# A change to a kernel

A Trainium2 kernel in Tile. Each change is traced through the code before it is run; then its result is given, and at the end why.

## The inputs

From the reference program:

~~~python
D_MODEL = 1024
BATCH = 1
SEQ = 1024
DEPTH = 1
PLE_DIM = 256
CONV_DIM = D_MODEL
CONV_K = 3
RET_HEADS = 8
RET_DK = D_MODEL // 16
RET_DV = 2 * RET_DK
QK_W = RET_HEADS * RET_DK
V_W = RET_HEADS * RET_DV
RET_CHUNK = 128
ROPE_BASE = 10000.0
N_GROUPS = 4
EXPERTS_PER_GROUP = 8
N_EXPERTS = N_GROUPS * EXPERTS_PER_GROUP
TOP_K_IN_GROUP = 2
D_EXPERT = D_MODEL // 2
MOE_BLOCK = 128
EPS = 1e-6
W_IN_WIDTHS = (CONV_DIM, CONV_DIM, CONV_DIM, QK_W, QK_W, V_W, V_W, D_MODEL, D_MODEL)
W_IN_TOTAL = sum(W_IN_WIDTHS)
kernel_name = 'hybrid_conv_retention_hmoe'
_drawn_inputs = setup_inputs
def setup_inputs(seed: int = 0) -> dict:
    key = jax.random.key(seed)
    ks = jax.random.split(key, 24)
    f32 = jnp.float32
    def nrm(k, shape, scale):
        return jax.random.normal(k, shape, f32) * scale
    def gain(k, shape):
        return 1.0 + 0.02 * jax.random.normal(k, shape, f32)
    L = DEPTH
    return {
        'x': nrm(ks[0], (BATCH, SEQ, D_MODEL), 1.0),
        'p': nrm(ks[1], (DEPTH, BATCH, SEQ, PLE_DIM), 1.0),
        'g_mix': gain(ks[2], (L, D_MODEL)),
        'w_in': nrm(ks[3], (L, D_MODEL, W_IN_TOTAL), D_MODEL ** -0.5),
        'conv_w': nrm(ks[4], (L, CONV_K, CONV_DIM), CONV_K ** -0.5),
        'g_ret': gain(ks[5], (L, V_W)),
        'w_out_conv': nrm(ks[6], (L, CONV_DIM, D_MODEL), CONV_DIM ** -0.5),
        'w_out_ret': nrm(ks[7], (L, V_W, D_MODEL), V_W ** -0.5),
        'w_o': nrm(ks[8], (L, D_MODEL, D_MODEL), D_MODEL ** -0.5),
        'g_moe': gain(ks[9], (L, D_MODEL)),
        'w_rg': nrm(ks[10], (L, D_MODEL, N_GROUPS), D_MODEL ** -0.5),
        'b_rg': nrm(ks[11], (L, N_GROUPS), 0.01),
        'w_re': nrm(ks[12], (L, D_MODEL, N_EXPERTS), D_MODEL ** -0.5),
        'b_re': nrm(ks[13], (L, N_EXPERTS), 0.01),
        'w_exp_gate': nrm(ks[14], (L, N_EXPERTS, D_MODEL, D_EXPERT), D_MODEL ** -0.5),
        'w_exp_up': nrm(ks[15], (L, N_EXPERTS, D_MODEL, D_EXPERT), D_MODEL ** -0.5),
        'w_exp_down': nrm(ks[16], (L, N_EXPERTS, D_EXPERT, D_MODEL), D_EXPERT ** -0.5),
        'g_ple_in': gain(ks[17], (L, D_MODEL)),
        'w_ple_gate': nrm(ks[18], (L, D_MODEL, D_MODEL), D_MODEL ** -0.5),
        'w_ple_proj': nrm(ks[19], (L, PLE_DIM, D_MODEL), PLE_DIM ** -0.5),
        'g_ple_post': gain(ks[20], (L, D_MODEL)),
        'g_final': gain(ks[21], (D_MODEL,)),
    }
def setup_inputs(seed=0):
    import zlib
    import numpy as np
    out = dict(_drawn_inputs(seed))
    spreads = {}
    factors = {'g_ret': 4.861,
     'b_rg': 19.622,
     'b_re': 12.433,
     'g_ple_in': 22.902,
     'g_ple_post': 23.034,
     'g_final': 7.538,
     'g_moe': 3.354}
    for name, (base, spread) in spreads.items():
        noise = np.random.default_rng([zlib.crc32(name.encode()), seed]).standard_normal(out[name].shape)
        drawn = base * np.exp(spread * noise) if base else spread * noise
        out[name] = __import__('jax').numpy.asarray(drawn.astype(out[name].dtype))
    for name, factor in factors.items():
        out[name] = (out[name] * factor).astype(out[name].dtype)
    return out
~~~

## The kernel

This version passes the check below. Parts that the changes do not touch are left out, as marked.

~~~python
from contextlib import ExitStack
import numpy as np
import concourse.bass as bass
import concourse.tile as tile
from concourse import mybir
from concourse.bass import ds
from concourse._compat import with_exitstack
F32 = mybir.dt.float32
F32R = mybir.dt.float32r
BF = mybir.dt.bfloat16
I32 = mybir.dt.int32
AF = mybir.ActivationFunctionType
OP = mybir.AluOpType
AX = mybir.AxisListType
PSUM = bass.MemoryType.PSUM
DRAM = bass.MemoryType.DRAM
S, D, NH, DK, DV = 1024, 1024, 8, 64, 128
NG, EG, NE, DE, PD = 4, 8, 32, 512, 256
HT = 512
EPS = 1e-6
OOB = 5000.0
CAP = 96
NX = 24
C_ID, C_TRI, C_ONE, C_IOTA = 0, 128, 256, 384
C_TOK, C_REV4, C_REV8, C_MH, C_IOX, C_KC, C_ALL = 512, 528, 532, 540, 541, 565, 576
C_CAUS, C_QD, C_KD, C_G, C_MIX = 576, 704, 1216, 1224, 1228
C_CS, C_N = 1228, 2252
# ... lines 28 to 41 left out
    lg = np.log1p(-np.exp2(-5.0 - np.arange(NH, dtype=np.float64)))
# ... lines 43 to 56 left out
def tile_kernel(ctx, tc, cst, x, p, g_mix, w_in, conv_w, g_ret, w_out_conv, w_out_ret, w_o, g_moe,
# ... lines 58 to 60 left out
    V, A, P, T, Y = nc.vector, nc.scalar, nc.gpsimd, nc.tensor, nc.sync
# ... lines 62 to 64 left out
    w_ple_gate, w_ple_proj = w_ple_gate[0], w_ple_proj[0]
    w_exp_gate, w_exp_up, w_exp_down = w_exp_gate[0], w_exp_up[0], w_exp_down[0]
    def row_bcast(src, n):
        return bass.AP(tensor=src.tensor, offset=src.offset, ap=[[0, 128], [1, n]])
    cons = ctx.enter_context(tc.tile_pool(name="cons", bufs=1, side="left"))
    big = ctx.enter_context(tc.tile_pool(name="big", bufs=8, side="left"))
    dram = ctx.enter_context(tc.tile_pool(name="dram", bufs=1, space=DRAM))
    wst = ExitStack()
    wp = wst.enter_context(tc.tile_pool(name="wp", bufs=3, side="left", reuse_waits="tile"))
    dst = ExitStack()
    wk = dst.enter_context(tc.tile_pool(name="wk", bufs=2, side="right", reuse_waits="tile"))
    ps = dst.enter_context(tc.tile_pool(name="ps", bufs=1, space=PSUM, reuse_waits="tile"))
    def bt(name, dt=F32R):
        return big.tile([128, 4096], dt, name=name, tag="big", bufs=8)
    def w2k(name, dt=F32):
        return wk.tile([128, 512], dt, name=name, tag="w2k", bufs=7)
    def w4k(name, dt=F32):
        return wk.tile([128, 1024], dt, name=name, tag="w4k", bufs=2)
    def acc(name):
        return ps.tile([128, 512], F32, name=name, tag="acc", bufs=3)
    def trp(name):
        return ps.tile([128, 4, 128], F32, name=name, tag="tr", bufs=1)
    cs = cons.tile([128, C_ALL], F32, name="cs")
    Y.dma_start(out=cs, in_=cst[:, 0:C_ALL])
    cm = wk.tile([128, C_MIX - C_ALL], F32, name="cm", bufs=1)
    Y.dma_start(out=cm, in_=cst[:, C_ALL:C_MIX])
    ident = cs[:, C_ID:C_ID + 128]
# ... lines 92 to 101 left out
    mh = cs[:, C_MH:C_MH + 1]
    iox = cs[:, C_IOX:C_IOX + NX]
    kcap = cs[:, C_KC:C_KC + 10]
    vr = wk.tile([48, 128], F32, name="vr", bufs=1)
    Y.dma_start(out=vr[0:8], in_=g_mix.rearrange("o (a b) -> (o a) b", b=128))
    Y.dma_start(out=vr[8:16], in_=g_ret.rearrange("o (a b) -> (o a) b", b=128))
    Y.dma_start(out=vr[16:40], in_=conv_w[0].rearrange("k (a b) -> (k a) b", b=128))
    Y.dma_start(out=vr[40:48], in_=g_ple_in.rearrange("o (a b) -> (o a) b", b=128))
    vt = cons.tile([128, 48], F32, name="vt")
# ... lines 111 to 114 left out
    wr = cons.tile([128, 8, 36], F32, name="wr")
    Y.dma_start(out=wr[:, :, 0:4], in_=w_rg[0].rearrange("(p k) n -> p k n", k=8))
    Y.dma_start(out=wr[:, :, 4:36], in_=w_re[0].rearrange("(p k) n -> p k n", k=8))
    br = cons.tile([128, 36], F32, name="br")
    Y.dma_start(out=br[:, 0:4], in_=row_bcast(b_rg, 4))
    Y.dma_start(out=br[:, 4:36], in_=row_bcast(b_re, 32))
    state = wk.tile([128, 4, 256], F32, name="state", bufs=1)
    V.memset(state, 0.0)
    carry = wk.tile([128, 8, 2], F32, name="carry", bufs=1)
    V.memset(carry, 0.0)
    rwt = cons.tile([128, 8, 2], F32, name="rwt")
    asg = cons.tile([128, 2, 8, 32], F32, name="asg")
    asum = wk.tile([128, 8, 32], F32, name="asum", bufs=1)
    rank = cons.tile([128, 2, 8], F32, name="rank")
    lst = cons.tile([CAP, 32], F32, name="lst")
    x2d = dram.tile([S, D], F32, name="x2d")
    h2d = dram.tile([S, D], F32, name="h2d")
    yd = dram.tile([2 * S, D], F32, name="yd")
    pled = dram.tile([S, D], F32, name="pled")
    def split(src, hi, lo):
        A.activation(hi, src, AF.Copy)
        V.tensor_tensor(lo, src, hi, op=OP.subtract)
    def mm3(o, lh, ll, rh, rl, start, stop, skip=False):
        T.matmul(o, lh, rh, start=start, stop=False, skip_group_check=skip)
        T.matmul(o, lh, rl, start=False, stop=False, skip_group_check=skip)
        T.matmul(o, ll, rh, start=False, stop=stop, skip_group_check=skip)
    def wchunk(src, k0, nk, c0, nn, name):
        raw = wp.tile([128, 1024], F32, name=name + "r", tag="raw", bufs=2)
        hl = wp.tile([128, 2, 1024], F32R, name=name + "s", tag="hl", bufs=3)
        Y.dma_start(out=raw.rearrange("p (k n) -> p k n", k=nk),
                    in_=src[k0 * 128:(k0 + nk) * 128, c0:c0 + nn].rearrange("(k p) n -> p k n", p=128))
        split(raw, hl[:, 0], hl[:, 1])
        return hl.rearrange("p s (k n) -> p s k n", k=nk)
    def rstd(ss, n, name):
        m = wk.tile([128, 8], F32, name=name, tag="sm", bufs=4)
        w = ss.shape[-1]
        V.tensor_scalar(m[:, :w], ss, 1.0 / n, EPS, op0=OP.mult, op1=OP.add)
        P.tensor_tensor(m[:, :w], m[:, :w], mh.to_broadcast([128, w]), op=OP.pow)
        return m[:, :w]
    def sumsq(src, name, pool=wk):
        s = pool.tile([128, 8], F32, name=name, tag="sm", bufs=4)
        j = pool.tile([128, 1024], BF, name=name + "j", tag="w2k", bufs=7)
        A.activation(j, src, AF.Square, accum_out=s[:, 0:1])
        return s[:, 0:1]
    def norm_T(hf):
        hh, hl_ = bt("hh"), bt("hl")
        hv = hh.rearrange("p (k t) -> p k t", k=8)
        lv = hl_.rearrange("p (k t) -> p k t", k=8)
        for t in range(4):
            xt = w4k("xt")
            Y.dma_start(out=xt, in_=x[(hf * 4 + t) * 128:(hf * 4 + t + 1) * 128])
            rs = rstd(sumsq(xt, "xss"), D, "xrs")
            V.tensor_scalar(xt, xt, rs, None, op0=OP.mult)
            for g in range(2):
                pt = trp("xtp")
                for j in range(4):
                    k = g * 4 + j
                    T.transpose(pt[:, j], xt[:, k * 128:(k + 1) * 128], ident)
                ht = w2k("ht")
                h4 = ht.rearrange("p (a b) -> p a b", a=4)
                V.tensor_tensor(h4, pt, gmix[:, g * 4:g * 4 + 4, None].to_broadcast([128, 4, 128]), op=OP.mult)
                sl = (slice(None), slice(g * 4, g * 4 + 4), slice(t * 128, (t + 1) * 128))
                split(h4, hv[sl], lv[sl])
        return hv, lv
    def fm(o, wc, f, hv, lv):
        for k in range(8):
            mm3(o, wc[:, 0, k, f * 128:(f + 1) * 128], wc[:, 1, k, f * 128:(f + 1) * 128], hv[:, k], lv[:, k],
                k == 0, k == 7)
    def qkv(hf, hv, lv):
        qk = bt("qk", F32).rearrange("p (s t n) -> p s t n", s=2, t=4)
        vv = bt("vv", F32).rearrange("p (t n) -> p t n", t=4)
        rt = wk.tile([128, 4, 2, 64], F32, name="rt", bufs=1)
        Y.dma_start(out=rt.rearrange("p t s d -> p (t s d)"),
                    in_=cst[:, C_CS + hf * 512:C_CS + hf * 512 + 512])
        cosT, sinT = rt[:, :, 0], rt[:, :, 1]
        for cc in range(8):
# ... lines 191 to 227 left out
    def retention(hf, c, qk, vv, oT):
# ... lines 229 to 241 left out
        sm = []
        for par in range(2):
            sp = ps.tile([128, 4, 128], F32, name="sp", tag="S", bufs=2)
# ... lines 245 to 248 left out
            V.tensor_tensor(sb, sp, caus[:, None, :].to_broadcast([128, 4, 128]), op=OP.mult)
            sm.append(sb)
        for b in range(2):
            op = ps.tile([128, 4, 128], F32, name="op", tag="o", bufs=1)
# ... lines 253 to 263 left out
            o_sb = w2k("osb").rearrange("p (a b) -> p a b", a=4)
            A.activation(o_sb, op, AF.Copy)
            sq = w2k("osq").rearrange("p (a b) -> p a b", a=4)
            A.activation(sq, op, AF.Square)
            ss = wk.tile([128, 8], F32, name="oss", tag="sm", bufs=4)
            V.tensor_reduce(ss[:, 0:4], sq, axis=AX.X, op=OP.add)
            rs = rstd(ss[:, 0:4], DV, "ors")
            V.tensor_tensor(o_sb, o_sb, rs[:, :, None].to_broadcast([128, 4, 128]), op=OP.mult)
            pt = trp("otp")
            for j in range(4):
                T.transpose(pt[:, j], o_sb[:, j], ident)
            A.activation(oT[:, 4 * b:4 * b + 4, c * 128:(c + 1) * 128], pt, AF.Copy)
        if last:
            return
        kv = ps.tile([128, 4, 128], F32, name="kv", tag="kv", bufs=1)
# ... lines 279 to 283 left out
        for par in range(2):
            r = slice(par * 64, par * 64 + 64)
            sv = state[r, :, par * 128:par * 128 + 128]
            V.tensor_tensor(sv, sv, kv[r], op=OP.add)
            V.tensor_tensor(sv, sv, Gd[r, :, None].to_broadcast([64, 4, 128]), op=OP.mult)
    def conv_ft(f, wu, wc_, wb, j, hv, lv, zh, zl):
        u = acc("u")
        fm(u, wu, j, hv, lv)
        us = w2k("us")
        A.activation(us, u, AF.Copy)
        c = acc("c")
        fm(c, wc_, j, hv, lv)
        cu = wk.tile([128, 514], F32, name="cu", tag="cu", bufs=2)
        P.tensor_copy(cu[:, 0:2], carry[:, f])
        V.tensor_tensor(cu[:, 2:514], c, us, op=OP.mult)
        P.tensor_copy(carry[:, f], cu[:, 512:514])
        cv = w2k("cv")
        V.tensor_scalar(cv, cu[:, 0:512], cw[:, f:f + 1], None, op0=OP.mult)
        V.scalar_tensor_tensor(cv, cu[:, 1:513], cw[:, 8 + f:9 + f], cv, op0=OP.mult, op1=OP.add)
        V.scalar_tensor_tensor(cv, cu[:, 2:514], cw[:, 16 + f:17 + f], cv, op0=OP.mult, op1=OP.add)
        b = acc("b")
        fm(b, wb, j, hv, lv)
        V.tensor_tensor(cv, b, cv, op=OP.mult)
        split(cv, zh[:, f], zl[:, f])
    def sg_ft(f, ws, hv, lv, oT, rh, rl):
        s = acc("s")
        fm(s, ws, 0, hv, lv)
        sig = w2k("sig")
        A.activation(sig, s, AF.Sigmoid)
        V.scalar_tensor_tensor(sig, s, gret[:, f:f + 1], sig, op0=OP.mult, op1=OP.mult)
        V.tensor_tensor(sig, sig, oT[:, f], op=OP.mult)
        split(sig, rh[:, f], rl[:, f])
    def mix_ft(f, hv, lv, zh, zl, rh, rl, mhv, mlv):
        tt = []
        for mcol, ysrc, ah, al in ((7168, w_out_ret, rh, rl), (6144, w_out_conv, zh, zl)):
# ... lines 319 to 326 left out
        V.tensor_tensor(tt[0], tt[0], tt[1], op=OP.add)
        split(tt[0], mhv[:, f], mlv[:, f])
    def out_proj(hf, mhv, mlv):
        x2 = bt("x2", F32).rearrange("p (t n) -> p t n", t=4)
        Y.dma_start(out=x2, in_=x[hf * 512:(hf + 1) * 512].rearrange("(t p) n -> p t n", p=128))
        for cc in range(4):
            a = [acc("oa"), acc("ob")]
            for kh in range(2):
                wc = wchunk(w_o, kh * 4, 4, cc * 256, 256, "wo")
                for t in range(4):
                    for k in range(4):
                        kk = kh * 4 + k
                        mm3(a[t // 2][:, (t % 2) * 256:(t % 2) * 256 + 256],
                            mhv[:, kk, t * 128:(t + 1) * 128], mlv[:, kk, t * 128:(t + 1) * 128],
                            wc[:, 0, k], wc[:, 1, k], kk == 0 and t % 2 == 0, kk == 7, True)
            for b in range(2):
                sl = x2[:, b * 2:b * 2 + 2, cc * 256:(cc + 1) * 256]
                V.tensor_tensor(sl, a[b].rearrange("p (t n) -> p t n", t=2), sl, op=OP.add)
        return x2
    def router(hf, x2, gm):
        lg = wk.tile([128, 4, 36], F32, name="lg", bufs=1)
        for t in range(4):
            gt = hf * 4 + t
            Y.dma_start(out=x2d[gt * 128:(gt + 1) * 128], in_=x2[:, t])
            rs = rstd(sumsq(x2[:, t], "x2s"), D, "x2r")
            h2 = w4k("h2")
            V.scalar_tensor_tensor(h2, x2[:, t], rs, gm, op0=OP.mult, op1=OP.mult)
            Y.dma_start(out=h2d[gt * 128:(gt + 1) * 128], in_=h2)
            h2v = h2.rearrange("p (a k) -> p k a", k=8)
            hTs = []
            for g in range(2):
                pt = trp("h2p")
                for j in range(4):
                    T.transpose(pt[:, j], h2v[:, g * 4 + j], ident)
                hT = w2k("h2T").rearrange("p (a b) -> p a b", a=4)
                A.activation(hT, pt, AF.Copy)
                hTs.append(hT)
            lp = ps.tile([128, 512], F32, name="lp", tag="kv", bufs=1)
            for k in range(8):
                T.matmul(lp[:, 0:36], hTs[k // 4][:, k % 4], wr[:, k], start=k == 0, stop=k == 7)
            V.tensor_tensor(lg[:, t], lp[:, 0:36], br, op=OP.add)
        def sm(shape, name):
            return wk.tile([128] + shape, F32, name=name, bufs=1)
# ... lines 370 to 372 left out
        V.tensor_reduce(gx, gl, axis=AX.X, op=OP.max)
        dg, g1, t1 = sm([4, 4], "dg"), sm([4, 4], "g1"), sm([4], "t1")
        V.tensor_tensor(dg, gl, gx[:, :, None].to_broadcast([128, 4, 4]), op=OP.subtract)
        V.tensor_scalar(g1, dg, 0.0, None, op0=OP.is_ge)
        V.tensor_tensor(g1, g1, rev4[:, None, :].to_broadcast([128, 4, 4]), op=OP.mult)
        V.tensor_reduce(t1, g1, axis=AX.X, op=OP.max)
        V.tensor_tensor(g1, g1, t1[:, :, None].to_broadcast([128, 4, 4]), op=OP.is_equal)
        el = sm([4, 4, 8], "el")
        V.tensor_tensor(el, lg[:, :, 4:36].rearrange("p t (g e) -> p t g e", g=4),
                        g1[:, :, :, None].to_broadcast([128, 4, 4, 8]), op=OP.mult)
        ei = sm([4, 8], "ei")
# ... lines 384 to 398 left out
        rp = ps.tile([128, 16, 32], F32, name="rp", tag="kv", bufs=1)
        for t in range(4):
            gt = hf * 4 + t
            for u in range(gt + 1):
                T.matmul(rp[:, t], ones if u < gt else tri, asum[:, u], start=u == 0, stop=u == gt)
        rsel = sm([2, 4, 32], "rsel")
        for s in range(2):
            V.tensor_tensor(rsel[:, s], asg[:, s, h4], rp[:, 0:4], op=OP.mult)
        V.tensor_reduce(rank[:, :, h4], rsel, axis=AX.X, op=OP.add)
        lp2 = ps.tile([128, 512], F32, name="lp2", tag="kv", bufs=1)
# ... lines 409 to 424 left out
        V.tensor_reduce(gw, dg, axis=AX.X, op=OP.add)
# ... lines 426 to 428 left out
        V.tensor_scalar(dn, e2, 1.0, None, op0=OP.add)
        V.tensor_tensor(dn, dn, gw, op=OP.mult)
        V.reciprocal(rwt[:, h4, 0], dn)
        V.tensor_tensor(rwt[:, h4, 1], rwt[:, h4, 0], e2, op=OP.mult)
    ple = {}
    def ple_load():
        raw, rows = bt("pr", F32), bt("prow", F32)
        Y.dma_start(out=raw[:, 0:2048].rearrange("p (t n) -> p t n", t=8),
                    in_=p.rearrange("(t p) n -> p t n", p=128))
        Y.dma_start(out=raw[:, 2048:4096].rearrange("p (k n) -> p k n", k=2),
                    in_=w_ple_proj.rearrange("(k p) n -> p k n", p=128))
        Y.dma_start(out=rows[:, 0:1024], in_=row_bcast(g_ple_post, 1024))
        ple.update(raw=raw, rows=rows)
    def ple_rest():
        raw, rows = ple["raw"], ple["rows"]
        hi, lo = bt("ph"), bt("pl")
        split(raw[:, 2048:4096], hi[:, 2048:4096], lo[:, 2048:4096])
        pv = raw[:, 0:2048].rearrange("p (t n) -> p t n", t=8)
        for k in range(2):
            for g in range(2):
                pt = trp("pTp")
                for j in range(4):
                    T.transpose(pt[:, j], pv[:, g * 4 + j, k * 128:(k + 1) * 128], ident)
                c0 = k * 1024 + g * 512
                split(pt.rearrange("p a b -> p (a b)"), hi[:, c0:c0 + 512], lo[:, c0:c0 + 512])
        for t in range(8):
            a = [acc("pa"), acc("pb")]
            s = wk.tile([128, 8], F32, name="pss", tag="sm", bufs=4)
            for b in range(2):
                for k in range(2):
                    l0, r0 = k * 1024 + t * 128, 2048 + k * 1024 + b * 512
                    mm3(a[b], hi[:, l0:l0 + 128], lo[:, l0:l0 + 128], hi[:, r0:r0 + 512], lo[:, r0:r0 + 512],
                        k == 0, k == 1)
                j = w2k("pj", BF)
                A.activation(j[:, 0:512], a[b], AF.Square, accum_out=s[:, b:b + 1])
            V.tensor_tensor(s[:, 2:3], s[:, 0:1], s[:, 1:2], op=OP.add)
            rs = rstd(s[:, 2:3], D, "prs")
            po = w4k("po")
            for b in range(2):
                V.scalar_tensor_tensor(po[:, b * 512:(b + 1) * 512], a[b], rs, rows[:, b * 512:(b + 1) * 512],
                                       op0=OP.mult, op1=OP.mult)
            Y.dma_start(out=pled[t * 128:(t + 1) * 128], in_=po)
    wsrc = {0: (w_exp_gate, 8), 1: (w_exp_up, 8), 2: (w_exp_down, 4)}
    def wview(e, w):
        src, k = wsrc[w]
        return src[e].rearrange("(p k) n -> p (k n)", k=k)
    def prefetch0():
        r = []
        for w in range(2):
            raw = bt("raw0", F32)
            Y.dma_start(out=raw, in_=wview(0, w))
            r.append(raw)
        return r
    hT = norm_T(0)
    late = None
    for hf in range(2):
        hv, lv = hT
        qk, vv = qkv(hf, hv, lv)
        if late is not None:
            router(0, *late)
        oT = bt("oT", F32).rearrange("p (f t) -> p f t", f=8)
        zh, zl = (bt(n).rearrange("p (f t) -> p f t", f=8) for n in ("zh", "zl"))
        for c in range(4):
            retention(hf, c, qk, vv, oT)
            for f in (2 * c, 2 * c + 1):
                wu = wchunk(w_in, 0, 8, f * 128, 128, "wu")
# ... lines 495 to 500 left out
        mhv, mlv = (bt(n).rearrange("p (f t) -> p f t", f=8) for n in ("mh", "ml"))
# ... lines 502 to 505 left out
        gm = w4k("gm")
        Y.dma_start(out=gm, in_=row_bcast(g_moe, 1024))
        x2 = out_proj(hf, mhv, mlv)
        late = (x2, gm)
    ple_load()
    pre = prefetch0()
    router(1, *late)
    ple_rest()
    if 'x2' in dbg:
        for t in range(8):
            xx = w4k("xx")
            Y.dma_start(out=xx, in_=x2d[t * 128:(t + 1) * 128])
            Y.dma_start(out=dbg['x2'][t * 128:(t + 1) * 128], in_=xx)
        Y.dma_start(out=dbg['lst'], in_=lst)
        Y.dma_start(out=dbg['rwt'], in_=rwt)
        Y.dma_start(out=dbg['rank'], in_=rank)
    fl = cons.tile([128, 16], F32, name="fl")
    bid = cons.tile([128, 16], F32, name="bid")
    pos = cons.tile([128, 16], F32, name="pos")
    ebt = cons.tile([128, NX], F32, name="ebt")
    nxi = cons.tile([128, 1], I32, name="nxi")
    def extra_blocks():
        def sm(shape, name):
            t = w2k(name)[0:shape[0], 0:int(np.prod(shape[1:]))]
            return t.rearrange("p (a b) -> p a b", a=shape[1]) if len(shape) == 3 else t
# ... lines 531 to 535 left out
        V.tensor_reduce(fl, cmp_, axis=AX.X, op=OP.add)
        V.scalar_tensor_tensor(pos, fl, -float(CAP), rk, op0=OP.mult, op1=OP.add)
        cp = ps.tile([128, 512], F32, name="xp0", tag="kv", bufs=1)
# ... lines 539 to 545 left out
        V.tensor_reduce(ex, c7, axis=AX.X, op=OP.add)
        sp = ps.tile([128, 512], F32, name="xp1", tag="kv", bufs=1)
# ... lines 548 to 556 left out
        V.tensor_reduce(bid, sel, axis=AX.X, op=OP.add)
        V.tensor_tensor(bid, bid, fl, op=OP.add)
        has = sm([128, 16], "xhas")
        V.tensor_scalar(has, fl, 0.5, None, op0=OP.is_gt)
        V.tensor_tensor(bid, bid, has, op=OP.mult)
        V.tensor_scalar(bid, bid, -1.0, None, op0=OP.add)
        ep = ps.tile([128, 512], F32, name="xp2", tag="kv", bufs=1)
# ... lines 564 to 569 left out
        bp = ps.tile([128, 512], F32, name="xp3", tag="kv", bufs=1)
# ... lines 571 to 578 left out
    mr = mst.enter_context(tc.tile_pool(name="mr", bufs=4, side="left", reuse_waits="tile"))
    mw = mst.enter_context(tc.tile_pool(name="mw", bufs=1, side="right", reuse_waits="tile"))
    mp = mst.enter_context(tc.tile_pool(name="mp", bufs=1, space=PSUM, reuse_waits="tile"))
    fi = mw.tile([CAP, 2, 32], F32, name="fi")
    ii = cons.tile([CAP, 2, 32], I32, name="ii")
    def rows_to_index(src, ga, sc):
        V.tensor_scalar(sc, src, 0.5, OOB + 1.0, op0=OP.is_lt, op1=OP.mult)
        V.scalar_tensor_tensor(sc, src, -1.0, sc, op0=OP.add, op1=OP.add)
        V.tensor_scalar(ga, sc, float(S), -float(S), op0=OP.is_ge, op1=OP.mult)
        V.tensor_tensor(ga, ga, sc, op=OP.add)
# ... lines 589 to 591 left out
    for i in range(2):
        g = mw.tile([CAP, 1024], F32, name=f"xg{i}")
        P.memset(g, 0.0)
        xgs.append(g)
    def gather(e):
        g = xgs[e % 2]
        P.indirect_dma_start(out=g, out_offset=None, in_=h2d,
                             in_offset=bass.IndirectOffsetOnAxis(ap=ii[:, 0, e:e + 1], axis=0),
                             bounds_check=S - 1, oob_is_err=False)
        return g
    def wexp(e, w):
        hi, lo = bt("eh"), bt("el")
        v = wview(e, w)
        for h in range(2):
            sl = slice(h * 2048, h * 2048 + 2048)
            if e == 0 and w < 2:
                split(pre[w][:, sl], hi[:, sl], lo[:, sl])
            else:
                raw = mr.tile([128, 2048], F32, name="mraw", tag="mraw", bufs=4)
# ... lines 611 to 614 left out
    def expert_x(e):
        gv = gather(e).rearrange("t (a k) -> t k a", k=8)
        xh = mw.tile([128, 8, CAP], F32R, name="xh", tag="xh", bufs=2)
        xl = mw.tile([128, 8, CAP], F32R, name="xl", tag="xl", bufs=2)
        for g in range(2):
            pt = mp.tile([128, 4, CAP], F32, name="xp", tag="xp", bufs=2)
            for j in range(4):
                T.transpose(pt[:, j], gv[:, g * 4 + j], ident[0:CAP, 0:CAP])
            split(pt, xh[:, g * 4:g * 4 + 4], xl[:, g * 4:g * 4 + 4])
        return xh, xl
    def expert_in(e, xt):
        xh, xl = xt
        pp = []
        for w in range(2):
            wh, wl = wexp(e, w)
            o = mp.tile([CAP, 512], F32, name="gu"[w], tag="gu"[w], bufs=1)
# ... lines 631 to 633 left out
        sg = mw.tile([CAP, 512], F32, name="sg")
        A.activation(sg, pp[0], AF.Silu)
        hd = mw.tile([CAP, 512], F32, name="hd")
        V.tensor_tensor(hd, pp[1], sg, op=OP.mult)
        return hd
    def expert_hT(hd):
        hv = hd.rearrange("t (a k) -> t k a", k=4)
        pt = mp.tile([128, 4, CAP], F32, name="hp", tag="hp", bufs=1)
        for j in range(4):
            T.transpose(pt[:, j], hv[:, j], ident[0:CAP, 0:CAP])
        th = mw.tile([128, 4, CAP], F32R, name="th")
        tl = mw.tile([128, 4, CAP], F32R, name="tl")
        split(pt, th, tl)
        return th, tl
    def expert_out(e, ht):
        th, tl = ht
        wh, wl = wexp(e, 2)
        yt = mw.tile([CAP, 1024], F32, name="yt", bufs=2)
        for b in range(2):
            o = mp.tile([CAP, 512], F32, name="y", tag="y", bufs=2)
            for k in range(4):
                mm3(o, th[:, k], tl[:, k], wh[:, k, b * 512:(b + 1) * 512], wl[:, k, b * 512:(b + 1) * 512],
                    k == 0, k == 3)
            A.activation(yt[:, b * 512:(b + 1) * 512], o, AF.Copy)
        P.indirect_dma_start(out=yd, out_offset=bass.IndirectOffsetOnAxis(ap=ii[:, 1, e:e + 1], axis=0),
                             in_=yt, in_offset=None, bounds_check=2 * S - 1, oob_is_err=False)
# ... lines 660 to 662 left out
        hd = expert_in(e, xt)
# ... lines 664 to 669 left out
    wg = []
    for c in range(2):
        hi, lo = bt("fh"), bt("fl")
        for h in range(2):
            raw = mr.tile([128, 2048], F32, name="mraw", tag="mraw", bufs=4)
# ... lines 675 to 680 left out
    ctr = cons.tile([128, 1], F32, name="ctr")
    V.memset(ctr, 0.0)
    n_extra = nc.values_load(nxi[0:1, 0:1], min_val=0, max_val=NX - 1)
    with tc.For_i(0, n_extra, 1):
        with tc.tile_pool(name="lw", bufs=1, side="right") as lw, \
                tc.tile_pool(name="lp", bufs=1, space=PSUM) as lp:
            eq = lw.tile([128, NX], F32, name="leq")
            ef = lw.tile([128, 1], F32, name="lef")
            ei = lw.tile([128, 1], I32, name="lei")
# ... lines 690 to 695 left out
            for w in range(3):
                src, k = wsrc[w]
                raw = bt("lraw", F32)
                Y.dma_start(out=raw, in_=src[ds(ev, 1)].rearrange("o (p k) n -> p (o k n)", k=k))
                ws.append(raw.rearrange("p (k n) -> p k n", k=k))
            lp1 = lp.tile([128, 512], F32, name="lps", bufs=1)
            lid = lw.tile([128, 16], F32, name="lid")
# ... lines 703 to 705 left out
            for i in range(16):
                oh1 = lw.tile([128, CAP], F32, name="loh", bufs=2)
                V.tensor_scalar(oh1, iota[:, 0:CAP], pos[:, i:i + 1], None, op0=OP.is_equal)
                T.matmul(lp1[0:CAP, 0:1], oh1, lid[:, i:i + 1], start=i == 0, stop=i == 15)
            ll = lw.tile([CAP, 1], F32, name="ll")
            lf = lw.tile([CAP, 2], F32, name="lf")
            li = lw.tile([CAP, 2], I32, name="li")
# ... lines 713 to 715 left out
            xg = lw.tile([CAP, 1024], F32, name="lxg")
# ... lines 717 to 721 left out
            xt = lw.tile([128, 8, CAP], F32, name="lxt")
            for g in range(2):
                pt = lp.tile([128, 4, CAP], F32, name="lpt", bufs=2)
# ... lines 725 to 728 left out
            for w in range(2):
                o = lp.tile([CAP, 512], F32, name="lg" + "gu"[w], bufs=1)
# ... lines 731 to 733 left out
            hd = lw.tile([CAP, 512], F32, name="lhd")
# ... lines 735 to 737 left out
            pt = lp.tile([128, 4, CAP], F32, name="lpt", bufs=2)
            for j in range(4):
                T.transpose(pt[:, j], hv[:, j], ident[0:CAP, 0:CAP])
            th = lw.tile([128, 4, CAP], F32, name="lth")
            A.activation(th, pt, AF.Copy)
            yt = lw.tile([CAP, 1024], F32, name="lyt")
            for b in range(2):
                o = lp.tile([CAP, 512], F32, name="ly", bufs=1)
# ... lines 746 to 751 left out
    fw = ctx.enter_context(tc.tile_pool(name="fw", bufs=2, side="right", reuse_waits="tile"))
    fp = ctx.enter_context(tc.tile_pool(name="fp", bufs=1, space=PSUM, reuse_waits="tile"))
    gf = fw.tile([128, 1024], F32, name="gf", bufs=1)
    Y.dma_start(out=gf, in_=row_bcast(g_final, 1024))
    def frstd(src, name):
        s = fw.tile([128, 2], F32, name=name, bufs=2)
        j = fw.tile([128, 1024], BF, name=name + "j", bufs=1)
        A.activation(j, src, AF.Square, accum_out=s[:, 0:1])
        V.tensor_scalar(s[:, 0:1], s[:, 0:1], 1.0 / D, EPS, op0=OP.mult, op1=OP.add)
        P.tensor_tensor(s[:, 1:2], s[:, 0:1], mh, op=OP.pow)
        return s[:, 1:2]
    def fin_head(t):
        sl = slice(t * 128, (t + 1) * 128)
        ft = bt("ft", F32).rearrange("p (s n) -> p s n", s=4)
        Y.dma_start(out=ft[:, 0], in_=x2d[sl])
        Y.dma_start(out=ft[:, 3], in_=pled[sl])
        Y.dma_start(out=ft[:, 1], in_=yd[t * 128:(t + 1) * 128])
        Y.dma_start(out=ft[:, 2], in_=yd[S + t * 128:S + (t + 1) * 128])
        for s in range(2):
            V.scalar_tensor_tensor(ft[:, 0], ft[:, 1 + s], rwt[:, t, s:s + 1], ft[:, 0], op0=OP.mult, op1=OP.add)
        rs = frstd(ft[:, 0], "f1")
        V.tensor_scalar(ft[:, 1], ft[:, 0], rs, None, op0=OP.mult)
        th = fw.tile([128, 8, 128], F32R, name="fth")
        tl = fw.tile([128, 8, 128], F32R, name="ftl")
        for g in range(2):
            pt = fp.tile([128, 4, 128], F32, name="fpt", bufs=2)
            for j in range(4):
                k = g * 4 + j
                T.transpose(pt[:, j], ft[:, 1, k * 128:(k + 1) * 128], ident)
            h4 = fw.tile([128, 4, 128], F32, name="fh4")
            V.tensor_tensor(h4, pt, gpin[:, g * 4:g * 4 + 4, None].to_broadcast([128, 4, 128]), op=OP.mult)
            split(h4, th[:, g * 4:g * 4 + 4], tl[:, g * 4:g * 4 + 4])
        return ft, th, tl
    def fin_tail(t, hd):
        ft, th, tl = hd
        for c in range(2):
            o = fp.tile([128, 512], F32, name="fo", bufs=4)
            for k in range(8):
                mm3(o, th[:, k], tl[:, k], wg[c][0][:, k], wg[c][1][:, k], k == 0, k == 7)
            cc = slice(c * 512, (c + 1) * 512)
            A.activation(ft[:, 2, cc], o, AF.Sigmoid)
            V.tensor_tensor(ft[:, 2, cc], ft[:, 2, cc], ft[:, 3, cc], op=OP.mult)
            V.tensor_tensor(ft[:, 0, cc], ft[:, 0, cc], ft[:, 2, cc], op=OP.add)
        rs = frstd(ft[:, 0], "f2")
        V.scalar_tensor_tensor(ft[:, 1], ft[:, 0], rs, gf, op0=OP.mult, op1=OP.mult)
        Y.dma_start(out=out[t * 128:(t + 1) * 128], in_=ft[:, 1])
    hd = fin_head(0)
    for t in range(8):
        nx = fin_head(t + 1) if t < 7 else None
        fin_tail(t, hd)
        hd = nx
_INS = ['x', 'p', 'g_mix', 'w_in', 'conv_w', 'g_ret', 'w_out_conv', 'w_out_ret', 'w_o', 'g_moe', 'w_rg', 'b_rg',
        'w_re', 'b_re', 'w_exp_gate', 'w_exp_up', 'w_exp_down', 'g_ple_in', 'w_ple_gate', 'w_ple_proj',
        'g_ple_post', 'g_final']
def kernel(**inputs):
# ... lines 807 to 810 left out
    args.append(nc.dram_tensor("consts_dram", (128, C_N), F32, kind="ExternalInput").ap())
    for name in _INS:
        a = np.ascontiguousarray(inputs[name])
        arrays[f"in_{name}_dram"] = a
        args.append(nc.dram_tensor(f"in_{name}_dram", a.shape, mybir.dt.from_np(a.dtype),
                                   kind="ExternalInput").ap())
    args.append(nc.dram_tensor("out_0_dram", (1, S, D), F32, kind="ExternalOutput").ap())
# ... lines 818 to 822 left out
~~~

## The check

Each version is built for the chip and then run in the instruction-level simulator with its race detector on. The run must end, and the outputs must be finite and agree with the reference within bounds. A version can fail by a data race, a semaphore race, a deadlock, NaN or inf, wrong values, a read of memory that it has not written, or a refusal by the build. The simulator fills memory that was never written with NaN and refuses most reads of bytes that still belong to an earlier tile. Tile gives a tile its slot at its first write; tiles of one tag take their slots in the order in which the code first writes them, while other ready work may be reordered; a deadlock over slots is found when the kernel is built.

## Change 1, to the kernel above

~~~diff
--- before.py
+++ after.py
@@ -130,7 +130,6 @@
     x2d = dram.tile([S, D], F32, name="x2d")
     h2d = dram.tile([S, D], F32, name="h2d")
     yd = dram.tile([2 * S, D], F32, name="yd")
-    pled = dram.tile([S, D], F32, name="pled")
     def split(src, hi, lo):
         A.activation(hi, src, AF.Copy)
         V.tensor_tensor(lo, src, hi, op=OP.subtract)
@@ -248,6 +247,7 @@
             sb = w2k("sb").rearrange("p (a b) -> p a b", a=4)
             V.tensor_tensor(sb, sp, caus[:, None, :].to_broadcast([128, 4, 128]), op=OP.mult)
             sm.append(sb)
+        osb = []
         for b in range(2):
             op = ps.tile([128, 4, 128], F32, name="op", tag="o", bufs=1)
             n = 0
@@ -261,7 +261,7 @@
                     T.matmul(op[:, (a_ % 2) * 2:(a_ % 2) * 2 + 2], qt[:, a_],
                              state[:, a_].rearrange("p (u v) -> p u v", u=2), start=False, stop=True,
                              skip_group_check=True)
-            o_sb = w2k("osb").rearrange("p (a b) -> p a b", a=4)
+            o_sb = wk.tile([128, 512], F32, name="osb", bufs=2).rearrange("p (a b) -> p a b", a=4)
             A.activation(o_sb, op, AF.Copy)
             sq = w2k("osq").rearrange("p (a b) -> p a b", a=4)
             A.activation(sq, op, AF.Square)
@@ -269,12 +269,15 @@
             V.tensor_reduce(ss[:, 0:4], sq, axis=AX.X, op=OP.add)
             rs = rstd(ss[:, 0:4], DV, "ors")
             V.tensor_tensor(o_sb, o_sb, rs[:, :, None].to_broadcast([128, 4, 128]), op=OP.mult)
-            pt = trp("otp")
-            for j in range(4):
-                T.transpose(pt[:, j], o_sb[:, j], ident)
-            A.activation(oT[:, 4 * b:4 * b + 4, c * 128:(c + 1) * 128], pt, AF.Copy)
+            osb.append(o_sb)
+        def turn():
+            for b in range(2):
+                pt = trp("otp")
+                for j in range(4):
+                    T.transpose(pt[:, j], osb[b][:, j], ident)
+                A.activation(oT[:, 4 * b:4 * b + 4, c * 128:(c + 1) * 128], pt, AF.Copy)
         if last:
-            return
+            return turn
         kv = ps.tile([128, 4, 128], F32, name="kv", tag="kv", bufs=1)
         for a_ in range(4):
             for par in range(2):
@@ -286,6 +289,7 @@
             sv = state[r, :, par * 128:par * 128 + 128]
             V.tensor_tensor(sv, sv, kv[r], op=OP.add)
             V.tensor_tensor(sv, sv, Gd[r, :, None].to_broadcast([64, 4, 128]), op=OP.mult)
+        return turn
     def conv_ft(f, wu, wc_, wb, j, hv, lv, zh, zl):
         u = acc("u")
         fm(u, wu, j, hv, lv)
@@ -328,6 +332,7 @@
         split(tt[0], mhv[:, f], mlv[:, f])
     def out_proj(hf, mhv, mlv):
         x2 = bt("x2", F32).rearrange("p (t n) -> p t n", t=4)
+        ss = wk.tile([128, 4, 4], F32, name="x2ss", bufs=2)
         Y.dma_start(out=x2, in_=x[hf * 512:(hf + 1) * 512].rearrange("(t p) n -> p t n", p=128))
         for cc in range(4):
             a = [acc("oa"), acc("ob")]
@@ -342,29 +347,38 @@
             for b in range(2):
                 sl = x2[:, b * 2:b * 2 + 2, cc * 256:(cc + 1) * 256]
                 V.tensor_tensor(sl, a[b].rearrange("p (t n) -> p t n", t=2), sl, op=OP.add)
-        return x2
-    def router(hf, x2, gm):
+                for t in (2 * b, 2 * b + 1):
+                    j = wk.tile([128, 256], BF, name="x2j", bufs=1)
+                    A.activation(j, x2[:, t, cc * 256:(cc + 1) * 256], AF.Square, accum_out=ss[:, t, cc:cc + 1])
+            if hf == 1:
+                prefetch(cc)
+        return x2, ss
+    def router(hf, x2, ss, gm):
         lg = wk.tile([128, 4, 36], F32, name="lg", bufs=1)
+        st = wk.tile([128, 8], F32, name="x2t", tag="sm", bufs=4)
+        V.tensor_reduce(st[:, 0:4], ss, axis=AX.X, op=OP.add)
+        rs = rstd(st[:, 0:4], D, "x2r")
+        h2 = bt("h2", F32).rearrange("p (t n) -> p t n", t=4)
+        lp = ps.tile([128, 4, 128], F32, name="lp", tag="kv", bufs=1)
         for t in range(4):
             gt = hf * 4 + t
-            Y.dma_start(out=x2d[gt * 128:(gt + 1) * 128], in_=x2[:, t])
-            rs = rstd(sumsq(x2[:, t], "x2s"), D, "x2r")
-            h2 = w4k("h2")
-            V.scalar_tensor_tensor(h2, x2[:, t], rs, gm, op0=OP.mult, op1=OP.mult)
-            Y.dma_start(out=h2d[gt * 128:(gt + 1) * 128], in_=h2)
-            h2v = h2.rearrange("p (a k) -> p k a", k=8)
-            hTs = []
+            V.scalar_tensor_tensor(h2[:, t], x2[:, t], rs[:, t:t + 1], gm, op0=OP.mult, op1=OP.mult)
+            Y.dma_start(out=h2d[gt * 128:(gt + 1) * 128], in_=h2[:, t])
+            h2v = h2[:, t].rearrange("p (a k) -> p k a", k=8)
             for g in range(2):
-                pt = trp("h2p")
+                pt = trp("h2p") if g == 0 else ps.tile([128, 4, 128], F32, name="h2q", tag="o", bufs=1)
                 for j in range(4):
                     T.transpose(pt[:, j], h2v[:, g * 4 + j], ident)
                 hT = w2k("h2T").rearrange("p (a b) -> p a b", a=4)
-                A.activation(hT, pt, AF.Copy)
-                hTs.append(hT)
-            lp = ps.tile([128, 512], F32, name="lp", tag="kv", bufs=1)
-            for k in range(8):
-                T.matmul(lp[:, 0:36], hTs[k // 4][:, k % 4], wr[:, k], start=k == 0, stop=k == 7)
-            V.tensor_tensor(lg[:, t], lp[:, 0:36], br, op=OP.add)
+                if g == 0:
+                    A.activation(hT, pt, AF.Copy)
+                else:
+                    V.tensor_copy(hT, pt)
+                for j in range(4):
+                    k = g * 4 + j
+                    T.matmul(lp[:, t, 0:36], hT[:, j], wr[:, k], start=k == 0, stop=k == 7)
+        V.tensor_tensor(lg, lp[:, :, 0:36], br[:, None, :].to_broadcast([128, 4, 36]), op=OP.add)
+        Y.dma_start(out=x2d[hf * 512:(hf + 1) * 512].rearrange("(t p) n -> p t n", p=128), in_=x2)
         def sm(shape, name):
             return wk.tile([128] + shape, F32, name=name, bufs=1)
         h4 = slice(hf * 4, hf * 4 + 4)
@@ -430,55 +444,17 @@
         V.tensor_tensor(dn, dn, gw, op=OP.mult)
         V.reciprocal(rwt[:, h4, 0], dn)
         V.tensor_tensor(rwt[:, h4, 1], rwt[:, h4, 0], e2, op=OP.mult)
-    ple = {}
-    def ple_load():
-        raw, rows = bt("pr", F32), bt("prow", F32)
-        Y.dma_start(out=raw[:, 0:2048].rearrange("p (t n) -> p t n", t=8),
-                    in_=p.rearrange("(t p) n -> p t n", p=128))
-        Y.dma_start(out=raw[:, 2048:4096].rearrange("p (k n) -> p k n", k=2),
-                    in_=w_ple_proj.rearrange("(k p) n -> p k n", p=128))
-        Y.dma_start(out=rows[:, 0:1024], in_=row_bcast(g_ple_post, 1024))
-        ple.update(raw=raw, rows=rows)
-    def ple_rest():
-        raw, rows = ple["raw"], ple["rows"]
-        hi, lo = bt("ph"), bt("pl")
-        split(raw[:, 2048:4096], hi[:, 2048:4096], lo[:, 2048:4096])
-        pv = raw[:, 0:2048].rearrange("p (t n) -> p t n", t=8)
-        for k in range(2):
-            for g in range(2):
-                pt = trp("pTp")
-                for j in range(4):
-                    T.transpose(pt[:, j], pv[:, g * 4 + j, k * 128:(k + 1) * 128], ident)
-                c0 = k * 1024 + g * 512
-                split(pt.rearrange("p a b -> p (a b)"), hi[:, c0:c0 + 512], lo[:, c0:c0 + 512])
-        for t in range(8):
-            a = [acc("pa"), acc("pb")]
-            s = wk.tile([128, 8], F32, name="pss", tag="sm", bufs=4)
-            for b in range(2):
-                for k in range(2):
-                    l0, r0 = k * 1024 + t * 128, 2048 + k * 1024 + b * 512
-                    mm3(a[b], hi[:, l0:l0 + 128], lo[:, l0:l0 + 128], hi[:, r0:r0 + 512], lo[:, r0:r0 + 512],
-                        k == 0, k == 1)
-                j = w2k("pj", BF)
-                A.activation(j[:, 0:512], a[b], AF.Square, accum_out=s[:, b:b + 1])
-            V.tensor_tensor(s[:, 2:3], s[:, 0:1], s[:, 1:2], op=OP.add)
-            rs = rstd(s[:, 2:3], D, "prs")
-            po = w4k("po")
-            for b in range(2):
-                V.scalar_tensor_tensor(po[:, b * 512:(b + 1) * 512], a[b], rs, rows[:, b * 512:(b + 1) * 512],
-                                       op0=OP.mult, op1=OP.mult)
-            Y.dma_start(out=pled[t * 128:(t + 1) * 128], in_=po)
     wsrc = {0: (w_exp_gate, 8), 1: (w_exp_up, 8), 2: (w_exp_down, 4)}
     def wview(e, w):
         src, k = wsrc[w]
         return src[e].rearrange("(p k) n -> p (k n)", k=k)
-    def prefetch0():
-        r = []
-        for w in range(2):
-            raw = bt("raw0", F32)
-            Y.dma_start(out=raw, in_=wview(0, w))
-            r.append(raw)
-        return r
+    pre = {}
+    def prefetch(i):
+        e, w = divmod(i, 3)
+        pre[e, w] = bt("raw0", F32)
+        for h in range(2):
+            sl = slice(h * 2048, h * 2048 + 2048)
+            Y.dma_start(out=pre[e, w][:, sl], in_=wview(e, w)[:, sl])
     hT = norm_T(0)
     late = None
     for hf in range(2):
@@ -489,8 +465,10 @@
         oT = bt("oT", F32).rearrange("p (f t) -> p f t", f=8)
         zh, zl = (bt(n).rearrange("p (f t) -> p f t", f=8) for n in ("zh", "zl"))
         for c in range(4):
-            retention(hf, c, qk, vv, oT)
+            turn = retention(hf, c, qk, vv, oT)
             for f in (2 * c, 2 * c + 1):
+                if f % 2:
+                    turn()
                 wu = wchunk(w_in, 0, 8, f * 128, 128, "wu")
                 wcg = wchunk(w_in, 0, 8, 1024 + f * 128, 128, "wc")
                 wb = wchunk(w_in, 0, 8, 2048 + f * 128, 128, "wb")
@@ -505,12 +483,9 @@
             hT = norm_T(1)
         gm = w4k("gm")
         Y.dma_start(out=gm, in_=row_bcast(g_moe, 1024))
-        x2 = out_proj(hf, mhv, mlv)
-        late = (x2, gm)
-    ple_load()
-    pre = prefetch0()
+        x2, ss = out_proj(hf, mhv, mlv)
+        late = (x2, ss, gm)
     router(1, *late)
-    ple_rest()
     if 'x2' in dbg:
         for t in range(8):
             xx = w4k("xx")
@@ -604,8 +579,8 @@
         v = wview(e, w)
         for h in range(2):
             sl = slice(h * 2048, h * 2048 + 2048)
-            if e == 0 and w < 2:
-                split(pre[w][:, sl], hi[:, sl], lo[:, sl])
+            if (e, w) in pre:
+                split(pre[e, w][:, sl], hi[:, sl], lo[:, sl])
             else:
                 raw = mr.tile([128, 2048], F32, name="mraw", tag="mraw", bufs=4)
                 Y.dma_start(out=raw, in_=v[:, sl])
@@ -667,6 +642,19 @@
             expert_out(e - 1, ht)
         ht = expert_hT(hd)
     expert_out(NE - 1, ht)
+    pv = mr.tile([128, 8, 256], F32, name="pv", tag="mraw", bufs=4)
+    Y.dma_start(out=pv, in_=p.rearrange("(t p) n -> p t n", p=128))
+    wv = mr.tile([128, 2048], F32, name="wv", tag="mraw", bufs=4)
+    Y.dma_start(out=wv.rearrange("p (k n) -> p k n", k=2), in_=w_ple_proj.rearrange("(k p) n -> p k n", p=128))
+    wpl, ppl = bt("wpl"), bt("ppl")
+    split(wv, wpl[:, 0:2048], wpl[:, 2048:4096])
+    for k in range(2):
+        for g in range(2):
+            pt = mp.tile([128, 4, 128], F32, name="pTp", tag="pTp", bufs=1)
+            for j in range(4):
+                T.transpose(pt[:, j], pv[:, g * 4 + j, k * 128:(k + 1) * 128], ident)
+            c0 = k * 1024 + g * 512
+            split(pt.rearrange("p a b -> p (a b)"), ppl[:, c0:c0 + 512], ppl[:, 2048 + c0:2048 + c0 + 512])
     wg = []
     for c in range(2):
         hi, lo = bt("fh"), bt("fl")
@@ -752,19 +740,38 @@
     fw = ctx.enter_context(tc.tile_pool(name="fw", bufs=2, side="right", reuse_waits="tile"))
     fp = ctx.enter_context(tc.tile_pool(name="fp", bufs=1, space=PSUM, reuse_waits="tile"))
     gf = fw.tile([128, 1024], F32, name="gf", bufs=1)
-    Y.dma_start(out=gf, in_=row_bcast(g_final, 1024))
+    gp = fw.tile([128, 1024], F32, name="gp", bufs=1)
+    Y.dma_start(out=gp, in_=row_bcast(g_ple_post, 1024))
     def frstd(src, name):
         s = fw.tile([128, 2], F32, name=name, bufs=2)
-        j = fw.tile([128, 1024], BF, name=name + "j", bufs=1)
+        j = fw.tile([128, 1024], BF, name="f1j", bufs=1)
         A.activation(j, src, AF.Square, accum_out=s[:, 0:1])
         V.tensor_scalar(s[:, 0:1], s[:, 0:1], 1.0 / D, EPS, op0=OP.mult, op1=OP.add)
         P.tensor_tensor(s[:, 1:2], s[:, 0:1], mh, op=OP.pow)
         return s[:, 1:2]
+    pls = []
+    def ple(t):
+        if t % 4 == 0:
+            pls.append(bt("ple", F32).rearrange("p (t n) -> p t n", t=4))
+        a = [fp.tile([128, 512], F32, name="pa", bufs=2) for _ in range(2)]
+        s = fw.tile([128, 2], F32, name="pss", bufs=2)
+        for b in range(2):
+            for k in range(2):
+                l0, r0 = k * 1024 + t * 128, k * 1024 + b * 512
+                mm3(a[b], ppl[:, l0:l0 + 128], ppl[:, 2048 + l0:2048 + l0 + 128],
+                    wpl[:, r0:r0 + 512], wpl[:, 2048 + r0:2048 + r0 + 512], k == 0, k == 1)
+            j = fw.tile([128, 1024], BF, name="f1j", bufs=1)
+            A.activation(j[:, 0:512], a[b], AF.Square, accum_out=s[:, b:b + 1])
+        V.tensor_tensor(s[:, 0:1], s[:, 0:1], s[:, 1:2], op=OP.add)
+        V.tensor_scalar(s[:, 0:1], s[:, 0:1], 1.0 / D, EPS, op0=OP.mult, op1=OP.add)
+        P.tensor_tensor(s[:, 1:2], s[:, 0:1], mh, op=OP.pow)
+        for b in range(2):
+            V.scalar_tensor_tensor(pls[-1][:, t % 4, b * 512:(b + 1) * 512], a[b], s[:, 1:2],
+                                   gp[:, b * 512:(b + 1) * 512], op0=OP.mult, op1=OP.mult)
     def fin_head(t):
         sl = slice(t * 128, (t + 1) * 128)
-        ft = bt("ft", F32).rearrange("p (s n) -> p s n", s=4)
+        ft = fw.tile([128, 3, 1024], F32, name="ft", bufs=3)
         Y.dma_start(out=ft[:, 0], in_=x2d[sl])
-        Y.dma_start(out=ft[:, 3], in_=pled[sl])
         Y.dma_start(out=ft[:, 1], in_=yd[t * 128:(t + 1) * 128])
         Y.dma_start(out=ft[:, 2], in_=yd[S + t * 128:S + (t + 1) * 128])
         for s in range(2):
@@ -790,16 +797,19 @@
                 mm3(o, th[:, k], tl[:, k], wg[c][0][:, k], wg[c][1][:, k], k == 0, k == 7)
             cc = slice(c * 512, (c + 1) * 512)
             A.activation(ft[:, 2, cc], o, AF.Sigmoid)
-            V.tensor_tensor(ft[:, 2, cc], ft[:, 2, cc], ft[:, 3, cc], op=OP.mult)
+            V.tensor_tensor(ft[:, 2, cc], ft[:, 2, cc], pls[t // 4][:, t % 4, cc], op=OP.mult)
             V.tensor_tensor(ft[:, 0, cc], ft[:, 0, cc], ft[:, 2, cc], op=OP.add)
         rs = frstd(ft[:, 0], "f2")
         V.scalar_tensor_tensor(ft[:, 1], ft[:, 0], rs, gf, op0=OP.mult, op1=OP.mult)
         Y.dma_start(out=out[t * 128:(t + 1) * 128], in_=ft[:, 1])
     hd = fin_head(0)
+    Y.dma_start(out=gf, in_=row_bcast(g_final, 1024))
+    nx = fin_head(1)
     for t in range(8):
-        nx = fin_head(t + 1) if t < 7 else None
+        ple(t)
+    for t in range(8):
         fin_tail(t, hd)
-        hd = nx
+        hd, nx = nx, (fin_head(t + 2) if t < 6 else None)
 _INS = ['x', 'p', 'g_mix', 'w_in', 'conv_w', 'g_ret', 'w_out_conv', 'w_out_ret', 'w_o', 'g_moe', 'w_rg', 'b_rg',
         'w_re', 'b_re', 'w_exp_gate', 'w_exp_up', 'w_exp_down', 'g_ple_in', 'w_ple_gate', 'w_ple_proj',
         'g_ple_post', 'g_final']
~~~

### Trace

1. Hunks in order.
- `pled` leaves DRAM.
- `retention`: `osb` moves from tag `w2k` to its own tag with 2 slots. The transposes move into `turn()`, which is returned.
- `out_proj`: gains `ss` [128,4,4] and junk `x2j`, and calls `prefetch(cc)` when `hf == 1`.
- `router`: one rstd for four tiles, `h2` becomes a `big` tile, `h2q` uses PSUM tag `o`, one `lp` bank holds four groups, one `x2d` store.
- `ple_load` and `ple_rest` go. `pre` becomes a dict of four tiles.
- After the experts: `pv`, `wv`, `wpl`, `ppl`, and PSUM tag `pTp`.
- Final phase: `gp`, `ple(t)`, PSUM `pa`, `ft` in `fw` with 3 slots, heads run two ahead.

2. `retention`: does `turn` read `osb` too late? For c=0, `osb` b=0 and b=1 take the two slots. `turn()` runs at f=1, before `retention(hf, 1, ...)` writes new ones; likewise c=3 at f=7. `c` and `osb` are locals of that call, so the closure is not rebound. Both the `last` path and the ordinary path return `turn`. All eight f blocks of `oT` for column block c are written by `4 * b:4 * b + 4`.

3. `oT` is now first written after conv_ft(f=0), so the `big` order becomes zh, zl, oT. In half 1, hh, hl, x2, qk, vv, h2 are six; zh and zl make eight; oT needs x2 or h2. Those are released by `router(0)`, which needs none of zh, zl, oT. The exact use in the left-out conv and gate lines is unseen, but nothing printed makes a cycle.

4. `out_proj`: `ss[:, t, cc:cc + 1]` is written for t 0..3 and cc 0..3, sixteen columns, all before `V.tensor_reduce(st[:, 0:4], ss, axis=AX.X...)`. The Square of `x2[:, t, ...]` follows the Vector add on the same slice, a tracked dependency. `x2ss` has two slots, and half 0's survives until `router(0)`.

5. `prefetch(cc)` and `wview` are defined before the main loop runs, so the names resolve. divmod gives (0,0), (0,1), (0,2), (1,0). For w=2 the view is k=4, n=1024, again 4096 columns. Slots: mh, ml, x2 plus four is seven, h2 is the eighth. Could h2 stall? It takes the last slot, or one from mh/ml. With x2 and h2 gone, eh/el of (0,0) and (0,1) use four slots. The pair for (1,0) takes those of pre[0,0] and pre[0,1], freed by splits already ordered earlier. The chain advances.

6. `router`: does `start` for t=1 spoil t=0 in the shared `lp` bank? The Trainium skill's PSUM page says first_mm clears bits, not data. Groups run one after another: all eight k of t finish before t+1 starts, and transposes go to `tr` and `o`. Columns t*128..t*128+35 are disjoint, so finished sums remain. The read `lp[:, :, 0:36]` covers only written columns. Its other operand `br` is in SBUF, so there is one PSUM input. The result is [128,4,36], matching `lg`. `rs[:, t:t + 1]` is a [128,1] scalar.

7. `x2d` store: row (t p) in, x2[p,t] out, matching the four former stores. h2d rows are stored per t before any gather. `late` has three members and `router(hf, x2, ss, gm)` takes them.

8. Experts' PSUM: xp 2, g 1, u 1, hp 1, y 2 is 7; `pTp` makes 8. A [128,4,128] fp32 tile is 2048 bytes, one bank. `pv` [128,8,256] fits the 8 KiB `mraw` slot, as does `wv`.

9. PLE indices: `c0 + j*128` = k*1024 + (g*4+j)*128 equals `l0 = k * 1024 + t * 128`. The low part is at +2048 on both sides. `wpl` high and low occupy 0:2048 and 2048:4096, and r0+512 peaks at 2048. All read bytes are written.

10. `big` across the dynamic loop: wpl, ppl, and four `fh`/`fl` tiles are held, six. The loop asks for three `lraw`, nine against eight. Is this a deadlock? lraw0 and lraw1 take the two free slots. The third DMA waits for a release. lraw0's readers are the w=0 matmuls, which need `xt`, built from the gather and `lpt`; nothing printed there reads lraw2. The first-write order of `big` is kept, and the matmuls are other ready work that may be scheduled ahead of the blocked DMA. No printed Sync-queue transfer behind it feeds the gate matmuls; a few lines are unseen. So the third load is only late. The back edge is a full barrier, so the next trip starts with both slots free.

11. After the loop, `ple` makes two `big` tiles at t=0 and t=4: six plus two is eight, exactly full. `ft` no longer uses `big`, so nothing further is asked.

12. Final PSUM: fpt 2, fo 4, pa 2 is 8. `ple` holds two `pa` per call, so the next call waits for both multiplies. The multiply has one PSUM input `a[b]`, with scalar `s[:, 1:2]` and `gp` in SBUF.

13. `s` in `ple`: columns 0 and 1 are Square sums, added into column 0, scaled, then GpSimd overwrites column 1 with the power after column 1 was read. Each is tracked on the tile. `f1j` is one junk slot written only by ScalarE.

14. Final SBUF: big 131072; fw = gf 4096 + gp 4096 + f1j 2048 + ft 36864 + fth 8192 + ftl 8192 + fh4 4096 = 67584 plus small ones; printed cons about 6.7 KB. The sum is near 205500 of about 212,800. The expert pools must already be closed, since their PSUM banks could not coexist with the loop's six. In the first phase `wk` grows by about 4.7 KB; its total includes left-out tiles and cannot be formed.

15. Pipelining: heads 0 and 1 fill both `fth` slots; tail(0) precedes head(2). The tuple evaluates `nx` before the new head, so t=5 makes head 7 and t=7 uses it. `ft` holds three at most. `gf` is loaded before tail(0). `pls[t // 4]` is filled for all t before any tail.

16. Weighing: no fault closed against the kernel. The riskiest new access is the third `lraw` with only two free slots; it is closed by `lraw0` being read by the gate matmuls without need of the third. Second is first-phase space, which cannot be summed. The forecast is a pass.

Verdict before the run: it passes the check (chance of passing: 70 in 100).

### Result

The version was refused by the build.

~~~text
ValueError: Not enough space for pool "wk" with 44.1875 kb per partition, max_allocated=0 in MemoryType.SB. There was 41.28125 kb per partition left
  Pool allocated at kernel.py:75
  line 829, in kernel: tile_kernel(tc, *args)
~~~

## Trying a fix

Step 14 left the first-phase total of `wk` open; the refusal supplies it: 44.1875 KB needed, 41.28125 left, short by 2.90625 KB or 2976 bytes. Of the 4736 bytes added per partition, the two `osb` slots are 4096. Tag `w4k` has lost `h2` and can hold both halves in one 4096-byte tile.

~~~diff
--- before.py
+++ after.py
@@ -249,4 +249,5 @@
             sm.append(sb)
         osb = []
+        ob = w4k("osb").rearrange("p (u a b) -> p u a b", u=2, a=4)
         for b in range(2):
             op = ps.tile([128, 4, 128], F32, name="op", tag="o", bufs=1)
@@ -262,5 +263,5 @@
                              state[:, a_].rearrange("p (u v) -> p u v", u=2), start=False, stop=True,
                              skip_group_check=True)
-            o_sb = wk.tile([128, 512], F32, name="osb", bufs=2).rearrange("p (a b) -> p a b", a=4)
+            o_sb = ob[:, b]
             A.activation(o_sb, op, AF.Copy)
             sq = w2k("osq").rearrange("p (a b) -> p a b", a=4)
~~~

Removing the separate tag saves 4096 bytes, so `wk` needs 40.1875 KB of the 41.28125 left. Each `retention` call takes one of two `w4k` slots and `turn` ends its use before the next call. In half 1 `gm` holds the other slot only until `router(0)`, which does not need `osb`. The left-out `w4k` uses and the nine-against-eight `big` demand in the dynamic loop remain risks, but the printed order shows no cycle, so a pass is likelier. Chance of passing: 72 in 100.

The patched version deadlocked.

~~~text
DeadlockException: Deadlock detected!
Tile lraw_13269 (needed by I-13234, BassTileLoopBlock from kernel.py::673) is waiting for a slot of tag 'big' of pool 'big' (bufs=8); only 6 of that tag's slots are held (by fh_13195, fh_13205, fl_13196, fl_13206, ppl_13164, wpl_13163), but this control-flow block can't start until as many are free as its body uses.
If the tiles on a line above must be live at the same time, raise bufs= for their tag or give some of them another tag.
  line 829, in kernel: with tile.TileContext(nc) as tc:
~~~

### A second try, on top of the first

The first fault is gone, since `wk` was accepted; another one that it hid now shows. Tag `big` has eight slots. `wpl` and `ppl`, which change 1 places before the dynamic loop, join two `fh` and two `fl` tiles there, so six are held. The body makes three `lraw` tiles, one for each `w`, and only two slots are free. Step 10 let the third load wait for a release inside the body; the message says that the block cannot start until as many slots are free as its body uses. Nothing held is released before the final phase. The loop must ask for at most two `big` slots. Moving the third weight tile to `lw` does that and keeps the PLE weights prepared before the loop, while moving the preparation would need other staging tiles.

~~~diff
--- before.py
+++ after.py
@@ -685,5 +685,5 @@
             for w in range(3):
                 src, k = wsrc[w]
-                raw = bt("lraw", F32)
+                raw = bt("lraw", F32) if w < 2 else lw.tile([128, 4096], F32, name="lraw2", bufs=1)
                 Y.dma_start(out=raw, in_=src[ds(ev, 1)].rearrange("o (p k) n -> p (o k n)", k=k))
                 ws.append(raw.rearrange("p (k n) -> p k n", k=k))
~~~

Two free `big` slots now meet the two that the body needs. The third tile adds 16384 bytes to `lw`, whose printed tiles come to about 16 KB; `big` and the printed `cons` leave about 75,000 bytes per partition, if the expert pools are closed as step 14 argues. After the loop the two `ple` tiles bring `big` to eight. The remaining risks are left-out `lw` tiles and a fault in the final phase; both look small. Chance of passing: 80 in 100.

The patched version passed the check.

The last run tests both patches together. The first patch was also built alone, and that build accepted `wk` before it stopped at the loop; the second was never built alone. The patched version was not run on a chip. The patch cures the fault: `wk` is really smaller and the loop body asks for two `big` slots. It gives up 16384 bytes in `lw`, and no printed overlap. The first try's "the printed order shows no cycle" gave no safety, since a block needs its slots before it starts. By the same count, one of the other two `lraw` tiles could move instead; that was not run.

## Why change 1 failed

A pool must fit the space left when it is allocated; this comes from the first message. Before the change, `wk` took 40512 bytes and had 1760 bytes of slack. A control-flow block must find free, before it starts, all the slots its body uses for tiles first written in it; this comes from the second message. Before the change, four `fh` and `fl` tiles and three `lraw` made seven, which fitted.

On a chip. The build refuses this version, so no program exists and nothing reaches a chip.

The trace in hindsight. Step 14 went wrong. It saw that `wk` grows "by about 4.7 KB" and stopped at "its total includes left-out tiles and cannot be formed". Step 16 then carried it as only a second risk. A full total was not needed, since a lower bound over the printed tiles already exceeds the room.

With tiles rounded up to 32 bytes, the printed `wk` tiles come to 44320 bytes. The largest are `w2k` 14336, `w4k` 8192, `cu` 4160, `osb` 4096, `state` 4096, `cm` 2624 and `rt` 2048. The room is at most about 212,800 − 131072 (`big`) − 32768 (`wp`) − 6720 (printed `cons`) = about 42,250 bytes. That overflows by about 2,000 with every unseen tile counted as zero.

Step 14 did sum the final phase, where `wk` and `wp` are gone, and skipped the tighter first phase.

Step 10 counted nine against eight rightly but judged it wrongly. It let the third `lraw` wait inside the body, behind matmuls that release the first. The body cannot begin with two free slots, so those matmuls never run. Step 16 repeated this as closed.

To carry over. When a tile is moved from a shared tag to its own tag, count its slots as pure growth unless the old tag loses slots or its slots become smaller. Then add up the printed tiles of the pools open at that time as a lower bound against the SBUF limit, even if some tiles are unseen. For a dynamic loop, where tiles that its body does not use hold slots of a tag across it, add those slots to all the tiles of that tag that its body uses, and do not count on a release inside the body.
